# A change to a kernel

A Trainium2 kernel in Tile for eight cores. Each change is traced through the code before it is run; then its result is given, and at the end why.

## The inputs

From the reference program:

~~~python
D_MODEL = 1024
BATCH = 1
SEQ = 1024
DEPTH = 1
CHUNK = 64
D_MIX = D_MODEL
D_HGRN = D_MIX // 2
D_CONV = D_MIX - D_HGRN
HGRN_HEAD_DIM = 128
HGRN_HEADS = D_HGRN // HGRN_HEAD_DIM
CONV_WIDTH = 3
CONV_GROUPS = 8
EPS = 1e-6
IN_COLS = 4 * D_HGRN + 4 * D_CONV
kernel_name = "hgrn2_shortconv_parallel_hybrid"
_drawn_inputs = setup_float32
def setup_float32(seed: int = 0) -> dict:
    key = jax.random.key(0)
    ks = jax.random.split(key, 9)
    f32 = jnp.float32
    x = jax.random.normal(ks[0], (BATCH, SEQ, D_MODEL), f32)
    norm_gain = 1.0 + 0.02 * jax.random.normal(ks[1], (DEPTH, D_MODEL), f32)
    w_in = jax.random.normal(ks[2], (DEPTH, D_MODEL, IN_COLS), f32) * D_MODEL ** -0.5
    lb_logits = 1.0 + 0.1 * jax.random.normal(ks[3], (DEPTH + 1, D_HGRN), f32)
    conv_w = jax.random.normal(ks[4], (DEPTH, CONV_WIDTH, D_CONV), f32) * CONV_WIDTH ** -0.5
    hgrn_norm_gain = 1.0 + 0.02 * jax.random.normal(ks[5], (DEPTH, D_HGRN), f32)
    conv_norm_gain = 1.0 + 0.02 * jax.random.normal(ks[6], (DEPTH, D_CONV), f32)
    w_out = jax.random.normal(ks[7], (DEPTH, D_MIX, D_MODEL), f32) * D_MIX ** -0.5
    final_norm_gain = 1.0 + 0.02 * jax.random.normal(ks[8], (D_MODEL,), f32)
    return {"x": x, "norm_gain": norm_gain, "w_in": w_in, "lb_logits": lb_logits,
            "conv_w": conv_w, "hgrn_norm_gain": hgrn_norm_gain,
            "conv_norm_gain": conv_norm_gain, "w_out": w_out,
            "final_norm_gain": final_norm_gain}
def setup_float32(seed=0):
    import zlib
    import numpy as np
    out = dict(_drawn_inputs(seed))
    spreads = {}
    factors = {}
    for name, (base, spread) in spreads.items():
        noise = np.random.default_rng([zlib.crc32(name.encode()), seed]).standard_normal(out[name].shape)
        drawn = base * np.exp(spread * noise) if base else spread * noise
        out[name] = __import__('jax').numpy.asarray(drawn.astype(out[name].dtype))
    for name, factor in factors.items():
        out[name] = (out[name] * factor).astype(out[name].dtype)
    return out
def setup_inputs():
    return {k: jnp.asarray(v).astype(jnp.bfloat16) for k, v in setup_float32(0).items()}
~~~

## The kernel

This version passes the check below.

~~~python
import ml_dtypes
import numpy as np
import concourse.bass as bass
import concourse.tile as tile
from concourse import mybir
from concourse.kernels.custom_comms.operand import DstId, remote_transfer
from concourse.libnrt import (
    TRN2_NUM_CORES_PER_NODE,
    PhysicalAddress,
    get_dma_mask_from_physical,
    logical_to_physical_core_id,
)
NODE = TRN2_NUM_CORES_PER_NODE
FP = mybir.dt.float32
BF = mybir.dt.bfloat16
ACT = mybir.ActivationFunctionType
ALU = mybir.AluOpType
P = 128
T = 512
EPS = 1e-6
def input_shard_spec():
    heads = ("core_b", "hbm")
    return {
        "x": (None, "core_a", None),
        "lb_logits": (None, heads),
        "conv_w": (None, None, heads),
        "hgrn_norm_gain": (None, heads),
        "conv_norm_gain": (None, heads),
    }
def _peer(node, lg, rank):
    src = logical_to_physical_core_id(lg, node, trn_type="TRN2")
    dst = logical_to_physical_core_id(lg - lg % 8 + rank, node, trn_type="TRN2")
    pa = PhysicalAddress.from_phys(dst)
    return DstId(rid=pa.rid, pnc=pa.pnc), get_dma_mask_from_physical(src, dst)
def _pick(mask, taken, n):
    free = [e for e in range(16) if (mask & ~taken) >> e & 1][:n]
    assert len(free) == n
    return sum(1 << e for e in free)
def kernel(tc: tile.TileContext, ins: dict, outs: list) -> None:
    nc = tc.nc
    x = ins["x"][0]
    w_in = ins["w_in"][0]
    w_out = ins["w_out"][0]
    out = outs[0][0]
    eye = np.eye(P, dtype=np.float32)
    s = np.arange(P)
    tri = (s[:, None] % 64 <= s[None, :64]).astype(np.float32)
    blk = (s[:, None] // 64 == s[None, :] // 64).astype(np.float32) / 64.0
    ctab = nc.inline_tensor(np.concatenate([eye, tri, blk], axis=1).astype(ml_dtypes.bfloat16), name="ctab")
    with (
        tc.sbuf_pool(name="sb", bufs=1) as sb,
        tc.psum_pool(name="ps", bufs=8) as ps,
    ):
        def bank(shape, dt=FP, name="bank"):
            return ps.tile(shape, dt, name=name, tag="bank")
        E = mybir.EngineType
        ms = tc.manual_schedule(engines={E.Activation, E.PE, E.DVE, E.Pool})
        ms.__enter__()
        nc.scalar.preload_act_table_set("silu_and_others")
        xt = []
        h_t = nc.tensor.partition_id() % 4
        for m in range(4):
            xm = sb.tile([P, 1024], BF, name=f"x{m}")
            nc.sync.dma_start(out=xm[:], in_=x[m * P : (m + 1) * P, :])
            xt.append(xm)
        rows = sb.tile([16, P], BF, name="rows")
        cst = sb.tile([P, 320], BF, name="cst")
        warm = sb.tile([P, T], BF, name="warm")
        nc.vector.memset(rows[:], 0.0)
        nc.vector.memset(warm[:], 0.0)
        nc.scalar.dma_start(out=cst[:], in_=ctab[:, :])
        nc.scalar.dma_start(out=rows[0:8, :], in_=ins["norm_gain"][0].rearrange("(r c) -> r c", c=P))
        nc.scalar.dma_start(out=rows[10:12, :], in_=ins["lb_logits"][:, :])
        nc.gpsimd.dma_start(out=rows[8:9, :], in_=ins["hgrn_norm_gain"][:, :])
        nc.gpsimd.dma_start(out=rows[9:10, :], in_=ins["conv_norm_gain"][:, :])
        nc.gpsimd.dma_start(out=rows[12:15, :], in_=ins["conv_w"][0])
        ident = cst[:, 0:128]
        tri2 = cst[:, 128:192]
        blkones = cst[:, 192:320]
        pid = nc.sync.partition_id()
        h_s = pid % 4
        col = dict(q=0, f=1, i=2, za=3, u=4, b=5, c=6, zb=7)
        w_v = w_in.rearrange("(k p) c -> p k c", p=P)
        W = {g: sb.tile([P, 8, P], BF, name=f"w_{g}") for g in col}
        def load_w(g):
            nc.sync.dma_start(out=W[g][:], in_=w_v[:, :, bass.ds(h_s * P + col[g] * 512, P)])
        for g in ("f", "i", "q", "u", "c"):
            load_w(g)
        wo = sb.tile([P, 8, 1024], BF, name="wo")
        def load_wo(which):
            for n in which:
                row = ((h_g + n % 4) % 4) * P + n // 4 * 512
                nc.gpsimd.dma_start(out=wo[:, n, :], in_=w_out[bass.ds(row, P), :])
        s_in = sb.tile([P, P + 2], BF, name="s_in")
        mix_in = [sb.tile([P, 3, P], BF, name=f"mix_in{i}") for i in range(2)]
        rb = sb.tile([P, 8, 1024], BF, name="rb")
        coll = tc.collective(
            replica_groups=[list(range(8))],
            shared_outs=[s_in[:], mix_in[0][:], mix_in[1][:], rb[:]],
            sems=13,
        )
        cc = coll.__enter__()
        sem_s = cc.sems[0]
        sem_m = cc.sems[1:3]
        sem_o = [None] + list(cc.sems[3:10])
        sem_h = [None] + list(cc.sems[10:13])
        def arms():
            for arm in tc.SwitchCoreId([mybir.EngineType.Pool], n=4 * NODE):
                yield arm.node_id_4 & 1, arm.logical, arm.logical % 8
        zero = sb.tile([P, P + 2], BF, name="zero")
        nc.gpsimd.memset(zero[:], 0.0)
        ones = sb.tile([P, P], BF, name="ones")
        nc.vector.memset(ones[:], 1.0 / P)
        unit = sb.tile([P, P], BF, name="unit")
        nc.vector.memset(unit[:], 1.0)
        nhalf = sb.tile([P, 1], FP, name="nhalf")
        nc.gpsimd.memset(nhalf[:], -0.5)
        epst = sb.tile([P, 1], FP, name="epst")
        nc.vector.memset(epst[:], EPS)
        reset = sb.tile([P, 2, P], BF, name="reset")
        nc.vector.memset(reset[:], 1.0)
        nc.vector.memset(reset[:, :, 0:1], 0.0)
        sc = sb.tile([P, 4, P], BF, name="sc")
        nc.vector.memset(sc[:], 0.0)
        par = sb.tile([P, 16], FP, name="par")
        lbd = sb.tile([P, 4], FP, name="lbd")
        nfb = sb.tile([P, 1], FP, name="nfb")
        gain_a, gain_b = par[:, 8:9], par[:, 9:10]
        fa, fb = lbd[:, 2:3], lbd[:, 3:4]
        cw = par[:, 12:15]
        hT = sb.tile([P, 8, T], BF, name="hT")
        ss = sb.tile([P, 8], FP, name="ss")
        rs = sb.tile([P, 4], FP, name="rs")
        diag = [sb.tile([P, P], BF, name=f"diag{m}") for m in range(4)]
        junk = [sb.tile([P, 1024], BF, name=f"junk{m}") for m in range(4)]
        wb = bank([P, T])
        def spin(n):
            for _ in range(n):
                nc.tensor.matmul(wb[:], warm[:, 0:P], warm[:], start=True, stop=True)
        spin(3)
        def stat_act(m, cut=640):
            nc.scalar.activation(junk[m][:, 0:cut], xt[m][:, 0:cut], ACT.Square, scale=1.0 / 32, accum_out=ss[:, m : m + 1])
        def stat_dve(m, cut=640):
            nc.vector.scalar_tensor_tensor(
                junk[m][:, cut:], xt[m][:, cut:], 1.0 / 1024, xt[m][:, cut:], ALU.mult, ALU.mult, accum_out=ss[:, m + 4 : m + 5])
        def stat_end(m):
            c = ss[:, m : m + 1]
            nc.vector.tensor_scalar(c, c, ss[:, m + 4 : m + 5], EPS, ALU.add, ALU.add)
            nc.gpsimd.tensor_tensor(rs[:, m : m + 1], c, nhalf[:], ALU.pow)
        def mkdiag(m):
            nc.vector.tensor_scalar(diag[m][:], ident, rs[:, m : m + 1], None, ALU.mult)
        pp = bank([P, 16], BF)
        def trans(tp, m):
            for k in range(8):
                nc.tensor.matmul(
                    tp[k // 2][:, k % 2, (m % 2) * P : (m % 2 + 1) * P], xt[m][:, k * P : (k + 1) * P], ident, start=True, stop=True)
        def evac_dve(pair, tp, j):
            sl = slice(pair * 256, (pair + 1) * 256)
            nc.vector.tensor_tensor(
                hT[:, 2 * j : 2 * j + 2, sl], tp[j][:], par[:, 2 * j : 2 * j + 2].unsqueeze(2).to_broadcast([P, 2, 256]), ALU.mult)
        def evac_act(pair, tp, j):
            sl = slice(pair * 256, (pair + 1) * 256)
            for i in range(2):
                k = 2 * j + i
                nc.scalar.activation(hT[:, k, sl], tp[j][:, i, :], ACT.Copy, scale=par[:, k : k + 1])
        th = sb.tile([P, T], FP, name="th")
        lf = sb.tile([P, T], FP, name="lf")
        kk = sb.tile([P, T], FP, name="kk")
        b = sb.tile([P, 4, P], FP, name="b")
        be = sb.tile([P, 4, P], FP, name="be")
        enb = sb.tile([P, T], FP, name="enb")
        eb = sb.tile([P, 4, P], FP, name="eb")
        kinv = sb.tile([P, T], BF, name="kinv")
        flat = lambda ap: ap.rearrange("p a c -> p (a c)")
        rsb = sb.tile([P, T], BF, name="rsb")
        tp0 = [bank([P, 2, 256]) for _ in range(4)]
        tp1 = [bank([P, 2, 256]) for _ in range(4)]
        for m in range(2):
            stat_act(m)
            stat_dve(m)
            stat_end(m)
            trans(tp0, m)
        nc.tensor.transpose(pp[:], rows[:], cst[0:16, 0:16])
        stat_act(2)
        stat_dve(2)
        nc.vector.tensor_copy(par[:], pp[:])
        evac_dve(0, tp0, 0)
        evac_act(0, tp0, 2)
        stat_end(2)
        evac_dve(0, tp0, 1)
        evac_act(0, tp0, 3)
        trans(tp1, 2)
        trans(tp1, 3)
        evac_dve(1, tp1, 0)
        evac_act(1, tp1, 2)
        stat_dve(3, 448)
        stat_act(3, 448)
        mkdiag(0)
        mkdiag(1)
        stat_end(3)
        evac_act(1, tp1, 3)
        evac_dve(1, tp1, 1)
        h_g = nc.gpsimd.partition_id() % 4
        mkdiag(2)
        rs_ps = [bank([P, 256]) for _ in range(2)]
        f_ps = [bank([P, 256]) for _ in range(2)]
        korder = [0, 1, 4, 5, 6, 7, 2, 3]
        def proj_f(hf, ks=korder):
            for k in ks:
                nc.tensor.matmul(f_ps[hf][:], W["f"][:, k, :], hT[:, k, hf * 256 : (hf + 1) * 256], start=(k == 0), stop=(k == 3))
        def rs_rows(hf):
            for m in (2 * hf, 2 * hf + 1):
                nc.tensor.matmul(rs_ps[hf][:, (m % 2) * P : (m % 2 + 1) * P], unit[:], diag[m][:], start=True, stop=True)
        def tanh_f(hf):
            sl = slice(hf * 256, (hf + 1) * 256)
            nc.vector.tensor_tensor(th[:, sl], f_ps[hf][:], rsb[:, sl], ALU.mult)
            nc.scalar.activation(th[:, sl], th[:, sl], ACT.Tanh, scale=0.5)
        def save_rs(hf):
            nc.scalar.copy(rsb[:, hf * 256 : (hf + 1) * 256], rs_ps[hf][:])
        v_ps = bank([P, 4, P])
        def proj_v(ms_, ks=range(8)):
            for m in ms_:
                for k in ks:
                    nc.tensor.matmul(v_ps[:, m, :], hT[:, k, m * P : (m + 1) * P], W["i"][:, k, :], start=(k == 0), stop=(k == 7))
        proj_f(0)
        proj_f(1, korder[:4])
        rs_rows(0)
        proj_f(1, korder[4:])
        save_rs(0)
        mkdiag(3)
        rs_rows(1)
        save_rs(1)
        proj_v(range(4))
        tanh_f(0)
        tanh_f(1)
        nc.vector.tensor_sub(lbd[:, 0:1], par[:, 10:11], par[:, 11:12])
        nc.scalar.activation(lbd[:, 1:2], lbd[:, 0:1], ACT.Tanh, scale=0.5)
        nc.vector.tensor_scalar(lbd[:, 2:3], lbd[:, 1:2], 0.25, 0.75, ALU.mult, ALU.add)
        nc.vector.tensor_scalar(lbd[:, 3:4], lbd[:, 1:2], -0.25, 0.25, ALU.mult, ALU.add)
        nc.vector.tensor_scalar(nfb[:], fb, -1.0, None, ALU.mult)
        for g in ("b", "za", "zb"):
            load_w(g)
        xr = sb.tile([P, 1024], BF, name="xr")
        nc.sync.dma_start(out=xr[:], in_=x[bass.ds(h_s * P, P), :])
        fg = sb.tile([P, 1024], BF, name="fg")
        nc.sync.dma_start(out=fg[:], in_=ins["final_norm_gain"][None, :].to_broadcast([P, 1024]))
        hn = sb.tile([P, 8, T], BF, name="hn")
        for k in range(4):
            nc.gpsimd.tensor_tensor(hn[:, k, :], hT[:, k, :], rsb[:], ALU.mult)
        load_wo([0, 4])
        def proj_k(acc, g, ks, rhs):
            for k in ks:
                nc.tensor.matmul(acc, W[g][:, k, :], rhs(k), start=(k == 0), stop=(k == 7))
        def raw(k):
            return hT[:, k, :]
        def full(k):
            return hn[:, k, :]
        nc.scalar.preload_act_table_set("natural_log_exp_and_others")
        halves = [(slice(h * 256, (h + 1) * 256), slice(2 * h, 2 * h + 2)) for h in range(2)]
        for sl, s2 in halves:
            nc.scalar.activation(lf[:, sl], th[:, sl], ACT.Ln, bias=fa, scale=fb)
            nc.vector.tensor_scalar(kk[:, sl], th[:, sl], nfb[:], fb, ALU.mult, ALU.add)
        def norm_dve(k):
            nc.vector.tensor_tensor(hn[:, k, :], hT[:, k, :], rsb[:], ALU.mult)
        norm_dve(4)
        v = sb.tile([P, 4, P], BF, name="v")
        def save_v(ms_):
            for m in ms_:
                nc.scalar.activation(v[:, m, :], v_ps[:, m, :], ACT.Copy, scale=rs[:, m : m + 1])
        save_v(range(2))
        q_ps = bank([P, T])
        proj_k(q_ps[:], "q", range(8), raw)
        for sl, s2 in halves:
            nc.vector.tensor_tensor_scan(flat(b[:, s2, :]), flat(reset[:]), lf[:, sl], 0.0, ALU.mult, ALU.add)
            nc.vector.tensor_tensor(be[:, s2, :], b[:, s2, :], b[:, s2, 63:64].to_broadcast([P, 2, P]), ALU.subtract)
        norm_dve(5)
        for sl, s2 in halves:
            nc.scalar.activation(enb[:, sl], flat(be[:, s2, :]), ACT.Exp, scale=-1.0)
            nc.vector.tensor_mul(kinv[:, sl], kk[:, sl], enb[:, sl])
            if s2.start == 0:
                save_v([2])
        nc.scalar.activation(flat(eb[:]), flat(be[:]), ACT.Exp)
        norm_dve(6)
        norm_dve(7)
        e63 = sb.tile([P, 4], FP, name="e63")
        nc.scalar.activation(e63[:], b[:, :, 63], ACT.Exp)
        save_v([3])
        u_p = bank([P, T])
        proj_k(u_p[:], "u", range(8), raw)
        kT_ps = bank([P, 4, P], BF)
        for m in range(4):
            nc.tensor.transpose(kT_ps[:, m, :], kinv[:, m * P : (m + 1) * P], ident)
        c_p = bank([P, T])
        def proj_c(ks):
            for k in ks:
                nc.tensor.matmul(c_p[:], W["c"][:, k, :], hn[:, k, :], start=(k == 4), stop=(k == 3))
        proj_c([4, 5, 0])
        kT = sb.tile([P, 4, P], BF, name="kT")
        nc.scalar.copy(kT[:], kT_ps[:])
        us = sb.tile([P, T], BF, name="us")
        ur = sb.tile([P, T], FP, name="ur")
        nc.scalar.copy(ur[:], u_p[:])
        nc.gpsimd.tensor_tensor(us[:], ur[:], rsb[:], ALU.mult)
        ebr = sb.tile([P, T], FP, name="ebr")
        nc.vector.tensor_mul(ebr[:], flat(eb[:]), rsb[:])
        qd = sb.tile([P, 4, P], BF, name="qd")
        nc.vector.tensor_mul(flat(qd[:]), q_ps[:], ebr[:])
        G = sb.tile([P, 4], FP, name="G")
        nc.vector.tensor_mul(G[:, 0:3], eb[:, 0:3, 127], e63[:, 1:4])
        up = bank([P, 4, P])
        for m in range(4):
            nc.tensor.matmul(up[:, m, :], kT[:, m, :], v[:, m, :], start=True, stop=True)
        proj_c([1, 6, 7, 2, 3])
        X = [None]
        t0 = sb.tile([P, P], FP, name="t0")
        nc.vector.tensor_copy(t0[:], up[:, 0, :])
        tcur = t0[:]
        pf = sb.tile([P, 4], FP, name="pf")
        nc.gpsimd.tensor_copy(pf[:, 0:1], e63[:, 0:1])
        for m in range(3):
            xm = sb.tile([P, P], BF, name=f"X{m + 1}")
            tn = sb.tile([P, P], FP, name=f"t{m + 1}")
            nc.vector.scalar_tensor_tensor(tn[:], tcur, G[:, m : m + 1], up[:, m + 1, :], ALU.mult, ALU.add)
            nc.scalar.activation(xm[:], tcur, ACT.Copy, scale=G[:, m : m + 1])
            X.append(xm)
            tcur = tn[:]
            nc.gpsimd.tensor_tensor(pf[:, m + 1 : m + 2], pf[:, m : m + 1], G[:, m : m + 1], ALU.mult)
        s_end = sb.tile([P, P + 2], BF, name="s_end")
        nc.vector.tensor_mul(s_end[:, P:], c_p[:, T - 2 :], us[:, T - 2 :])
        nc.vector.tensor_scalar(s_end[:, 0:P], tcur, eb[:, 3, 127:128], None, ALU.mult)
        for node, lg, r in arms():
            dst, mask = _peer(node, lg, r ^ 4)
            cc.remote_dma_fused([remote_transfer(
                dst_ids=[dst], dma_engine_mask=_pick(mask, 0, 8), remote_sem=sem_s.sem,
                src=s_end[:] if r < 4 else zero[:], dst=s_in[:])])
        cc.wait_inc(sem_s, 8, acquire=[s_in[:]])
        sd_ps = bank([P, 4, 64])
        sf_ps = bank([64, 4, 64])
        for m in range(4):
            lo, hi = kinv[:, m * P : m * P + 64], kinv[:, m * P + 64 : (m + 1) * P]
            nc.tensor.matmul(sd_ps[0:64, m, :], lo, qd[:, m, 0:64], start=True, stop=True)
            nc.tensor.matmul(sd_ps[64:128, m, :], hi, qd[:, m, 64:], start=True, stop=True)
            nc.tensor.matmul(sf_ps[:, m, :], lo, qd[:, m, 64:], start=True, stop=True)
        nc.scalar.copy(sc[0:64, :, 64:], sf_ps[:])
        cu = sb.tile([P, T + 2], BF, name="cu")
        qf = sb.tile([P, 4, P], BF, name="qf")
        nc.gpsimd.tensor_tensor(qf[:], qd[:], pf[:].unsqueeze(2).to_broadcast([P, 4, P]), ALU.mult)
        load_wo([1, 2, 3, 5, 6, 7])
        nc.vector.tensor_mul(cu[:, 2:], c_p[:], us[:])
        y1 = sb.tile([P, T], FP, name="y1")
        nc.scalar.activation(y1[:], cu[:, 2:], ACT.Copy, scale=cw[:, 2:3])
        for lo in (0, 64):
            part = slice(lo, lo + 64)
            nc.vector.tensor_tensor(
                sc[part, :, part], sd_ps[part], tri2[part].unsqueeze(1).to_broadcast([64, 4, 64]), ALU.mult)
        y2 = sb.tile([P, T], FP, name="y2")
        y3 = sb.tile([P, T], FP, name="y3")
        def tap(i, c0, c1):
            src, dst = ((y2, y3), (y1, y2))[i]
            nc.vector.scalar_tensor_tensor(
                dst[:, c0:c1], cu[:, i + c0 : i + c1], cw[:, i : i + 1], src[:, c0:c1], ALU.mult, ALU.add)
        tap(1, 2, T)
        nc.scalar.copy(cu[:, 0:2], s_in[:, P:])
        tap(1, 0, 2)
        tap(0, 0, T)
        t_b = bank([P, 12])
        t_p = [t_b[:, 0:4].rearrange("p (a c) -> p a c", c=1), t_b[:, 4:12].rearrange("p (a c) -> p a c", c=2)]
        b_p = bank([P, T])
        proj_k(b_p[:], "b", range(6), full)
        o_ps = bank([P, T])
        for m in range(4):
            nc.tensor.matmul(o_ps[:, m * P : (m + 1) * P], v[:, m, :], sc[:, m, :], start=(m == 0), stop=False, skip_group_check=True)
        for m in range(1, 4):
            nc.tensor.matmul(o_ps[:, m * P : (m + 1) * P], X[m][:], qd[:, m, :], start=False, stop=False, skip_group_check=True)
        nc.tensor.matmul(o_ps[:], s_in[:, 0:P], flat(qf[:]), start=False, stop=True, skip_group_check=True)
        proj_k(b_p[:], "b", range(6, 8), full)
        sq_a = sb.tile([P, T], BF, name="sq_a")
        nc.scalar.activation(sq_a[:], o_ps[:], ACT.Square)
        yb = sb.tile([P, T], BF, name="yb")
        nc.vector.tensor_mul(yb[:], b_p[:], y3[:])
        sq_b = sb.tile([P, T], BF, name="sq_b")
        nc.vector.tensor_mul(sq_b[:], yb[:], yb[:])
        r_p = [bank([P, 4, P]) for _ in range(2)]
        za_p = bank([P, T])
        zb_p = [bank([P, 256]) for _ in range(2)]
        lt = [sb.tile([P, 4, g], FP, name=f"lt{g}") for g in (1, 2)]
        rt = sb.tile([P, 4, 2], BF, name="rt")
        rw = [sb.tile([P, 4, g, P // g], BF, name=f"rw{g}") for g in (1, 2)]
        og = sb.tile([P, T], FP, name="og")
        def means(ab):
            sq, col_ = ((sq_a, ones[:, 0:1]), (sq_b, blkones[:, 0:P:64]))[ab]
            for m in range(4):
                nc.tensor.matmul(t_p[ab][:, m, :], sq[:, m * P : (m + 1) * P], col_, start=True, stop=True)
            nc.scalar.activation(lt[ab][:], t_p[ab], ACT.Ln, bias=epst[:])
        def spread(ab):
            for m in range(4):
                nc.tensor.matmul(
                    r_p[ab][:, m, :], flat(rw[ab][:, m]), ident, start=(m == 0), stop=(m == 3), skip_group_check=True)
        def proj_zb(hf, ks):
            for k in ks:
                nc.tensor.matmul(
                    zb_p[hf][:], W["zb"][:, k, :], hn[:, k, hf * 256 : (hf + 1) * 256], start=(k == 0), stop=(k == 7))
        means(0)
        nc.scalar.activation(rw[0][:, :, 0, :], lt[0][:].to_broadcast([P, 4, P]), ACT.Exp, scale=-0.5)
        proj_k(za_p[:], "za", range(4), full)
        spread(0)
        nc.scalar.activation(og[:], o_ps[:], ACT.Copy, scale=gain_a)
        means(1)
        nc.scalar.activation(rt[:], lt[1][:], ACT.Exp, scale=-0.5)
        nc.scalar.preload_act_table_set("silu_and_others")
        cols = [slice(n * 256, (n + 1) * 256) for n in range(4)]
        acc = [o_ps[:, cols[0]], b_p[:, cols[0]], r_p[0][:, 0:2, :].rearrange("p a c -> p (a c)")]
        def residual(n):
            nc.vector.tensor_copy(acc[n], xr[:, cols[n]])
        residual(1)
        residual(0)
        nc.vector.tensor_copy(rw[1][:], rt[:].unsqueeze(3).to_broadcast([P, 4, 2, 64]))
        proj_k(za_p[:], "za", range(4, 8), full)
        proj_zb(0, range(2))
        spread(1)
        proj_zb(0, range(2, 8))
        proj_zb(1, range(8))
        on = [sb.tile([P, T], BF, name=f"on{ab}") for ab in range(2)]
        sz_b = sb.tile([P, T], BF, name="sz_b")
        mix = [sb.tile([P, T], BF, name=f"mix{h}") for h in range(2)]
        def send_mix(ab):
            for node, lg, r in arms():
                tr, taken = [], 0
                for slot in range(3):
                    j = (r - slot - 1) % 4
                    dst, mask = _peer(node, lg, (r & 4) + j)
                    m = _pick(mask, taken, 4)
                    taken |= m
                    tr.append(remote_transfer(
                        dst_ids=[dst], dma_engine_mask=m, remote_sem=sem_m[ab].sem,
                        src=mix[ab][:, j * P : (j + 1) * P], dst=mix_in[ab][:, slot, :]))
                cc.remote_dma_fused(tr)
        nc.vector.tensor_mul(on[0][:], og[:], flat(r_p[0][:]))
        residual(2)
        sz_a = sb.tile([P, T], BF, name="sz_a")
        for hf in range(2):
            sl = slice(hf * 256, (hf + 1) * 256)
            nc.scalar.activation(sz_a[:, sl], za_p[:, sl], ACT.Silu)
            nc.vector.tensor_mul(mix[0][:, sl], on[0][:, sl], sz_a[:, sl])
        nc.vector.scalar_tensor_tensor(on[1][:], yb[:], gain_b, flat(r_p[1][:]), ALU.mult, ALU.mult)
        send_mix(0)
        for hf in range(2):
            sl = slice(hf * 256, (hf + 1) * 256)
            nc.scalar.activation(sz_b[:, sl], zb_p[hf][:], ACT.Silu)
            nc.vector.tensor_mul(mix[1][:, sl], on[1][:, sl], sz_b[:, sl])
        send_mix(1)
        nc.scalar.preload_act_table_set("natural_log_exp_and_others")
        pid_a = nc.scalar.partition_id()
        for ab in range(2):
            cc.wait_inc(sem_m[ab], 12, acquire=[mix_in[ab][:]])
        y = sb.tile([P, 1024], BF, name="y")
        yss = sb.tile([P, 9], FP, name="yss")
        yj = sb.tile([P, 1024], BF, name="yj")
        yo = sb.tile([P, 1024], BF, name="yo")
        acc.append(bank([P, 256])[:])
        nc.tensor.matmul(acc[3], ident, xr[:, cols[3]], start=True, stop=False, skip_group_check=True)
        for ab in range(2):
            for a, c in zip(acc, cols):
                nc.tensor.matmul(a, mix[ab][:, bass.ds(h_t * P, P)], wo[:, 4 * ab, c], start=False, stop=False, skip_group_check=True)
        for a, c in zip(acc, cols):
            for h in range(3):
                nc.tensor.matmul(a, mix_in[0][:, h, :], wo[:, 1 + h, c], start=False, stop=False, skip_group_check=True)
        for n, (a, c) in enumerate(zip(acc, cols)):
            for h in range(3):
                nc.tensor.matmul(a, mix_in[1][:, h, :], wo[:, 5 + h, c], start=False, stop=(h == 2), skip_group_check=True)
            nc.scalar.activation(yj[:, c], a, ACT.Square, accum_out=yss[:, n : n + 1])
        def gain(n):
            nc.vector.tensor_tensor(y[:, cols[n]], acc[n], fg[:, cols[n]], ALU.mult)
        gain(0)
        nc.vector.tensor_scalar(yss[:, 4:5], yss[:, 0:1], 1.0 / 1024, EPS, ALU.mult, ALU.add)
        gain(1)
        for n in (1, 2):
            nc.vector.scalar_tensor_tensor(yss[:, 4 + n : 5 + n], yss[:, n : n + 1], 1.0 / 1024, yss[:, 3 + n : 4 + n], ALU.mult, ALU.add)
        gain(2)
        gain(3)
        nc.scalar.activation(yss[:, 7:8], yss[:, 3:4], ACT.Ln, scale=1.0 / 1024, bias=yss[:, 6:7])
        nc.scalar.activation(yss[:, 8:9], yss[:, 7:8], ACT.Exp, scale=-0.5)
        lr = [slice(0, 512), slice(512, 1024)]
        for c in lr:
            nc.vector.tensor_scalar(yo[:, c], y[:, c], yss[:, 8:9], None, ALU.mult)
        ms.__exit__(None, None, None)
        via = {6: 3, 7: 5}
        back = {3: 6, 5: 7}
        for node, lg, r in arms():
            if r == 0:
                for k in (1, 2, 3):
                    for c, sem in zip(lr, (sem_h[k], sem_o[k])):
                        cc.wait_inc(sem, 16, acquire=[rb[:, k, c]])
                for k in range(4, 8):
                    cc.wait_inc(sem_o[k], 16 if k == 6 else 8, acquire=[rb[:, k, :]])
            else:
                def send(to, n, src, slot, sem):
                    dst, mask = _peer(node, lg, to)
                    cc.remote_dma_fused([remote_transfer(
                        dst_ids=[dst], dma_engine_mask=_pick(mask, 0, n), remote_sem=sem.sem, src=src, dst=slot)])
                if r < 4:
                    for c, sem in zip(lr, (sem_h[r], sem_o[r])):
                        send(0, 16, yo[:, c], rb[:, r, c], sem)
                else:
                    send(via.get(r, 0), 16 if r == 7 else 8, yo[:], rb[:, r, :], sem_o[r])
                if r in back:
                    k = back[r]
                    cc.wait_inc(sem_o[k], 8 if r == 3 else 16, acquire=[rb[:, k, :]])
                    send(0, 16 if r == 3 else 8, rb[:, k, :], rb[:, k, :], sem_o[k])
        coll.__exit__(None, None, None)
        def store(eng, idx, k, c, src):
            eng.dma_start(out=out[k * P : (k + 1) * P, c], in_=src, cond=(idx == 0))
        full_row = slice(0, 1024)
        sp, act = (nc.sync, pid), (nc.scalar, pid_a)
        store(*sp, 0, lr[0], yo[:, lr[0]])
        store(*act, 0, lr[1], yo[:, lr[1]])
        for q, k, n in ((sp, 1, 0), (act, 1, 1), (sp, 2, 0), (act, 3, 0), (sp, 4, 2), (act, 2, 1), (sp, 3, 1), (act, 5, 2), (sp, 6, 2), (act, 7, 2)):
            c = (lr + [full_row])[n]
            store(*q, k, c, rb[:, k, c])
~~~

## The check

Each version is built for the chip and then run in the instruction-level simulator with its race detector on. The run must end, and the outputs must be finite and agree with the reference within bounds. A version can fail by a data race, a semaphore race, a deadlock, NaN or inf, wrong values, a read of memory that it has not written, or a refusal by the build. The simulator fills memory that was never written with NaN and refuses most reads of bytes that still belong to an earlier tile. Tile gives a tile its slot at its first write; tiles of one tag take their slots in the order in which the code first writes them, while other ready work may be reordered; a deadlock over slots is found when the kernel is built.

## Change 1, to the kernel above

~~~diff
--- before.py
+++ after.py
@@ -89,8 +89,8 @@
         wo = sb.tile([P, 8, 1024], BF, name="wo")
         def load_wo(which):
             for n in which:
-                row = ((h_g + n % 4) % 4) * P + n // 4 * 512
-                nc.gpsimd.dma_start(out=wo[:, n, :], in_=w_out[bass.ds(row, P), :])
+                row = ((h_s + n % 4) % 4) * P + n // 4 * 512
+                nc.sync.dma_start(out=wo[:, n, :], in_=w_out[bass.ds(row, P), :])
         s_in = sb.tile([P, P + 2], BF, name="s_in")
         mix_in = [sb.tile([P, 3, P], BF, name=f"mix_in{i}") for i in range(2)]
         rb = sb.tile([P, 8, 1024], BF, name="rb")
@@ -200,7 +200,6 @@
         stat_end(3)
         evac_act(1, tp1, 3)
         evac_dve(1, tp1, 1)
-        h_g = nc.gpsimd.partition_id() % 4
         mkdiag(2)
         rs_ps = [bank([P, 256]) for _ in range(2)]
         f_ps = [bank([P, 256]) for _ in range(2)]
@@ -245,7 +244,9 @@
         fg = sb.tile([P, 1024], BF, name="fg")
         nc.sync.dma_start(out=fg[:], in_=ins["final_norm_gain"][None, :].to_broadcast([P, 1024]))
         hn = sb.tile([P, 8, T], BF, name="hn")
-        for k in range(4):
+        rs2 = sb.tile([P, T], BF, name="rs2")
+        nc.gpsimd.tensor_tensor(rs2[:], rsb[:], rsb[:], ALU.mult)
+        for k in range(5):
             nc.gpsimd.tensor_tensor(hn[:, k, :], hT[:, k, :], rsb[:], ALU.mult)
         load_wo([0, 4])
         def proj_k(acc, g, ks, rhs):
@@ -262,7 +263,7 @@
             nc.vector.tensor_scalar(kk[:, sl], th[:, sl], nfb[:], fb, ALU.mult, ALU.add)
         def norm_dve(k):
             nc.vector.tensor_tensor(hn[:, k, :], hT[:, k, :], rsb[:], ALU.mult)
-        norm_dve(4)
+        norm_dve(5)
         v = sb.tile([P, 4, P], BF, name="v")
         def save_v(ms_):
             for m in ms_:
@@ -273,34 +274,32 @@
         for sl, s2 in halves:
             nc.vector.tensor_tensor_scan(flat(b[:, s2, :]), flat(reset[:]), lf[:, sl], 0.0, ALU.mult, ALU.add)
             nc.vector.tensor_tensor(be[:, s2, :], b[:, s2, :], b[:, s2, 63:64].to_broadcast([P, 2, P]), ALU.subtract)
-        norm_dve(5)
         for sl, s2 in halves:
             nc.scalar.activation(enb[:, sl], flat(be[:, s2, :]), ACT.Exp, scale=-1.0)
             nc.vector.tensor_mul(kinv[:, sl], kk[:, sl], enb[:, sl])
             if s2.start == 0:
                 save_v([2])
         nc.scalar.activation(flat(eb[:]), flat(be[:]), ACT.Exp)
-        norm_dve(6)
-        norm_dve(7)
         e63 = sb.tile([P, 4], FP, name="e63")
         nc.scalar.activation(e63[:], b[:, :, 63], ACT.Exp)
         save_v([3])
         u_p = bank([P, T])
         proj_k(u_p[:], "u", range(8), raw)
+        c_p = bank([P, T])
+        def proj_c(ks):
+            for k in ks:
+                nc.tensor.matmul(c_p[:], W["c"][:, k, :], hT[:, k, :], start=(k == 0), stop=(k == 7))
+        proj_c(range(1))
         kT_ps = bank([P, 4, P], BF)
         for m in range(4):
             nc.tensor.transpose(kT_ps[:, m, :], kinv[:, m * P : (m + 1) * P], ident)
-        c_p = bank([P, T])
-        def proj_c(ks):
-            for k in ks:
-                nc.tensor.matmul(c_p[:], W["c"][:, k, :], hn[:, k, :], start=(k == 4), stop=(k == 3))
-        proj_c([4, 5, 0])
+        proj_c(range(1, 4))
         kT = sb.tile([P, 4, P], BF, name="kT")
         nc.scalar.copy(kT[:], kT_ps[:])
         us = sb.tile([P, T], BF, name="us")
         ur = sb.tile([P, T], FP, name="ur")
         nc.scalar.copy(ur[:], u_p[:])
-        nc.gpsimd.tensor_tensor(us[:], ur[:], rsb[:], ALU.mult)
+        nc.gpsimd.tensor_tensor(us[:], ur[:], rs2[:], ALU.mult)
         ebr = sb.tile([P, T], FP, name="ebr")
         nc.vector.tensor_mul(ebr[:], flat(eb[:]), rsb[:])
         qd = sb.tile([P, 4, P], BF, name="qd")
@@ -310,7 +309,7 @@
         up = bank([P, 4, P])
         for m in range(4):
             nc.tensor.matmul(up[:, m, :], kT[:, m, :], v[:, m, :], start=True, stop=True)
-        proj_c([1, 6, 7, 2, 3])
+        proj_c(range(4, 8))
         X = [None]
         t0 = sb.tile([P, P], FP, name="t0")
         nc.vector.tensor_copy(t0[:], up[:, 0, :])
@@ -345,35 +344,38 @@
         cu = sb.tile([P, T + 2], BF, name="cu")
         qf = sb.tile([P, 4, P], BF, name="qf")
         nc.gpsimd.tensor_tensor(qf[:], qd[:], pf[:].unsqueeze(2).to_broadcast([P, 4, P]), ALU.mult)
+        nc.gpsimd.memset(wo[:, 1, 0:1], 0.0)
         load_wo([1, 2, 3, 5, 6, 7])
-        nc.vector.tensor_mul(cu[:, 2:], c_p[:], us[:])
-        y1 = sb.tile([P, T], FP, name="y1")
-        nc.scalar.activation(y1[:], cu[:, 2:], ACT.Copy, scale=cw[:, 2:3])
         for lo in (0, 64):
             part = slice(lo, lo + 64)
             nc.vector.tensor_tensor(
                 sc[part, :, part], sd_ps[part], tri2[part].unsqueeze(1).to_broadcast([64, 4, 64]), ALU.mult)
+        nc.vector.tensor_mul(cu[:, 2:], c_p[:], us[:])
+        y1 = sb.tile([P, T], FP, name="y1")
+        nc.scalar.activation(y1[:], cu[:, 2:], ACT.Copy, scale=cw[:, 2:3])
         y2 = sb.tile([P, T], FP, name="y2")
         y3 = sb.tile([P, T], FP, name="y3")
         def tap(i, c0, c1):
             src, dst = ((y2, y3), (y1, y2))[i]
             nc.vector.scalar_tensor_tensor(
                 dst[:, c0:c1], cu[:, i + c0 : i + c1], cw[:, i : i + 1], src[:, c0:c1], ALU.mult, ALU.add)
+        norm_dve(6)
         tap(1, 2, T)
         nc.scalar.copy(cu[:, 0:2], s_in[:, P:])
         tap(1, 0, 2)
+        norm_dve(7)
         tap(0, 0, T)
         t_b = bank([P, 12])
         t_p = [t_b[:, 0:4].rearrange("p (a c) -> p a c", c=1), t_b[:, 4:12].rearrange("p (a c) -> p a c", c=2)]
         b_p = bank([P, T])
-        proj_k(b_p[:], "b", range(6), full)
+        proj_k(b_p[:], "b", range(4), full)
         o_ps = bank([P, T])
         for m in range(4):
             nc.tensor.matmul(o_ps[:, m * P : (m + 1) * P], v[:, m, :], sc[:, m, :], start=(m == 0), stop=False, skip_group_check=True)
         for m in range(1, 4):
             nc.tensor.matmul(o_ps[:, m * P : (m + 1) * P], X[m][:], qd[:, m, :], start=False, stop=False, skip_group_check=True)
         nc.tensor.matmul(o_ps[:], s_in[:, 0:P], flat(qf[:]), start=False, stop=True, skip_group_check=True)
-        proj_k(b_p[:], "b", range(6, 8), full)
+        proj_k(b_p[:], "b", range(4, 8), full)
         sq_a = sb.tile([P, T], BF, name="sq_a")
         nc.scalar.activation(sq_a[:], o_ps[:], ACT.Square)
         yb = sb.tile([P, T], BF, name="yb")
@@ -391,7 +393,6 @@
             sq, col_ = ((sq_a, ones[:, 0:1]), (sq_b, blkones[:, 0:P:64]))[ab]
             for m in range(4):
                 nc.tensor.matmul(t_p[ab][:, m, :], sq[:, m * P : (m + 1) * P], col_, start=True, stop=True)
-            nc.scalar.activation(lt[ab][:], t_p[ab], ACT.Ln, bias=epst[:])
         def spread(ab):
             for m in range(4):
                 nc.tensor.matmul(
@@ -400,27 +401,31 @@
             for k in ks:
                 nc.tensor.matmul(
                     zb_p[hf][:], W["zb"][:, k, :], hn[:, k, hf * 256 : (hf + 1) * 256], start=(k == 0), stop=(k == 7))
-        means(0)
-        nc.scalar.activation(rw[0][:, :, 0, :], lt[0][:].to_broadcast([P, 4, P]), ACT.Exp, scale=-0.5)
-        proj_k(za_p[:], "za", range(4), full)
-        spread(0)
-        nc.scalar.activation(og[:], o_ps[:], ACT.Copy, scale=gain_a)
-        means(1)
-        nc.scalar.activation(rt[:], lt[1][:], ACT.Exp, scale=-0.5)
-        nc.scalar.preload_act_table_set("silu_and_others")
         cols = [slice(n * 256, (n + 1) * 256) for n in range(4)]
         acc = [o_ps[:, cols[0]], b_p[:, cols[0]], r_p[0][:, 0:2, :].rearrange("p a c -> p (a c)")]
-        def residual(n):
-            nc.vector.tensor_copy(acc[n], xr[:, cols[n]])
-        residual(1)
-        residual(0)
+        def residual(copy, n):
+            copy(acc[n], xr[:, cols[n]])
+        means(0)
+        nc.scalar.activation(lt[0][:], t_p[0], ACT.Ln, bias=epst[:])
+        nc.scalar.activation(rw[0][:, :, 0, :], lt[0][:].to_broadcast([P, 4, P]), ACT.Exp, scale=-0.5)
+        nc.scalar.preload_act_table_set("silu_and_others")
+        nc.scalar.activation(og[:], o_ps[:], ACT.Copy, scale=gain_a)
+        residual(nc.scalar.copy, 0)
+        residual(nc.scalar.copy, 1)
+        proj_k(za_p[:], "za", range(3), full)
+        spread(0)
+        means(1)
+        nc.vector.tensor_scalar(lt[1][:], t_p[1], EPS, None, ALU.add)
+        nc.gpsimd.tensor_tensor(rt[:], lt[1][:], nhalf[:].unsqueeze(2).to_broadcast([P, 4, 2]), ALU.pow)
+        on = [sb.tile([P, T], BF, name=f"on{ab}") for ab in range(2)]
+        nc.vector.tensor_mul(on[0][:], og[:], flat(r_p[0][:]))
         nc.vector.tensor_copy(rw[1][:], rt[:].unsqueeze(3).to_broadcast([P, 4, 2, 64]))
-        proj_k(za_p[:], "za", range(4, 8), full)
+        residual(nc.vector.tensor_copy, 2)
+        proj_k(za_p[:], "za", range(3, 8), full)
         proj_zb(0, range(2))
         spread(1)
         proj_zb(0, range(2, 8))
         proj_zb(1, range(8))
-        on = [sb.tile([P, T], BF, name=f"on{ab}") for ab in range(2)]
         sz_b = sb.tile([P, T], BF, name="sz_b")
         mix = [sb.tile([P, T], BF, name=f"mix{h}") for h in range(2)]
         def send_mix(ab):
@@ -435,8 +440,6 @@
                         dst_ids=[dst], dma_engine_mask=m, remote_sem=sem_m[ab].sem,
                         src=mix[ab][:, j * P : (j + 1) * P], dst=mix_in[ab][:, slot, :]))
                 cc.remote_dma_fused(tr)
-        nc.vector.tensor_mul(on[0][:], og[:], flat(r_p[0][:]))
-        residual(2)
         sz_a = sb.tile([P, T], BF, name="sz_a")
         for hf in range(2):
             sl = slice(hf * 256, (hf + 1) * 256)
~~~

### Trace

1. The hunks, in the diff's order.
   - `load_wo`: moves from the gpsimd queue with `h_g` to the sync queue with `h_s`; touches `wo`, `w_out`.
   - The `h_g = ...` line goes.
   - New tile `rs2` [P,512] BF on Pool; the Pool `hn` loop covers k=0..4 instead of 0..3.
   - `norm_dve(5)` replaces `norm_dve(4)`; the old 5, 6, 7 calls go, and 6 and 7 return around the taps.
   - `c_p` is now fed from `hT`, starts at k=0 and stops at k=7, and is first written before `kT_ps`. `us` uses `rs2`.
   - `nc.gpsimd.memset(wo[:, 1, 0:1], 0.0)` is added; the `sc` masking moves ahead of `cu`.
   - `b_p` is split at 4 instead of 6.
   - `means` loses its Ln; residuals 0 and 1 go to ACT; `rt` comes from a Pool pow; `on` and `residual(2)` move up; the `za` split becomes 3 and 5.

2. `load_wo` indices. `row = ((h_s + n % 4) % 4) * P + n // 4 * 512`. With h_s=2: n=0 gives row 256, n=3 gives (5%4)*128=128, n=4 gives 256+512=768, n=7 gives 128+512=640. All are at most 896, and 128 rows fit in 1024. `h_s = pid % 4` is an SP value, defined before either call, and the DMA is issued on `nc.sync`, so value and engine agree. Does anything else use `h_g`? Its only reader was `load_wo`; the late matmuls use `h_t`. No cast is involved (BF to BF), and the Trainium skill's DMA page assigns plain loads to HWDGE. Closed.

3. The memset on `wo[:, 1, 0:1]`. Could the zero land after the loaded data? The memset precedes `load_wo([1, 2, 3, 5, 6, 7])` in program order and overlaps the bytes of n=1, so Tile records a write-after-write edge and that DMA waits for Pool. Bytes for n=0 and n=4 are disjoint. Could the wait close a cycle? SP waits for Pool past `cc.wait_inc(sem_s, 8, ...)`, `qf` and the memset. `qf` needs `qd` and `pf`, which need the q, f, i, u and c weights, loaded by earlier SP instructions that do not depend on this DMA. The peer's 8 increments come after its `s_end` (cores 0-3) or its `zero` (cores 4-7), and neither needs `wo[:, 1, :]`. SP may be reordered, but only consistently with these edges. No cycle.

4. `rs2`. Written by Pool as rsb*rsb after both `save_rs` calls; first read is `us` on Pool, `ur * rs2`. Both orders are tracked. Scale: `c_p` is now raw, carrying no rs; `u_p` is raw too. The product is c_raw * u_raw * rs², equal to the old (c_raw*rs)*(u_raw*rs). `s_end[:, P:]` uses the same `c_p` and `us`, so the two-column tail sent to the other half has the same scale. The square is rounded to BF once; the old path rounded `hn` and `us`. The growth is 1 KiB per partition, small.

5. `c_p` accumulation. Calls: range(1), range(1,4), range(4,8). Trips: k=0 start=True, k=1..6 neither, k=7 stop=True. All eight k occur once. Between them PE writes `kT_ps` and `up`; do these clear the bits? The PSUM page limits a clear to the bank and quadrants written, and these tiles are live together in other banks. `hT[:, k, :]` for all k was written by the four pairs of evacuations before. Closed.

6. Bank slots, 8 buffers, first writes in code order: wb; tp0 ×4; pp; tp1 ×4; f0; f1; rs0; rs1; v; q; u; c; kT; up; sd; sf; b; o; t; za; r0; zb0; r1; zb1; acc3.
   - At `c_p`: q and u are live; `v_ps` has its last read at `save_v([3])`, earlier. Then kT makes four.
   - At `up`: c remains, with q, u and kT already read. At sd and sf: c, sd, sf.
   - At `b_p`: c was read at `cu`, sd in the `sc` masking; all finished earlier in program order.
   - At `zb_p[1]`: b, o, t, za, r0, zb0, r1, zb1 = 8, exactly full with nothing older needed.
   - At acc3: t, za, r1, zb0 and zb1 are finished; b, o and r0 remain.
   A free slot exists at every first write, so no slot cycle.

7. `hn` writers against readers. Pool writes 0..4; DVE writes 5 early, then 6 before `tap(1, 2, T)` and 7 before `tap(0, 0, T)`. The first readers are `proj_k(b_p[:], "b", range(4), full)`, using 0..3, then range(4,8) after `o_ps`. All eight slices precede their reads in code order, and each is written exactly once. `za` and `zb` come later. `b_p` starts at k=0 and stops at k=7. Closed.

8. `sc` before `cu`. The diagonal blocks read `sd_ps` and write `sc[part, :, part]`; the `cu` line reads `c_p` and `us`. No shared bytes; `y1` still follows `cu`. The order on DVE changes nothing else.

9. ACT tables. After `sq_a`: Ln for `lt[0]`, Exp for `rw[0]`, then preload of the silu set, `og` Copy, two copies, later Silu. Does any Ln or Exp remain between this preload and the later natural_log preload? The `lt[1]` Ln and `rt` Exp are gone. The ScalarE page lists copy as filler in every set. Closed.

10. New `rt` path. `nc.vector.tensor_scalar(lt[1][:], t_p[1], EPS, None, ALU.add)` has one PSUM input and an SBUF output, both [P,4,2]. Pool then takes SBUF `lt[1]` and `nhalf` [P,1], unsqueezed to [P,1,1] and broadcast to [P,4,2]; both expanded dims have size 1. No PSUM operand reaches Pool. Result: (mean+eps)^-0.5, equal to exp(-0.5 ln(mean+eps)). `rw[1]` on DVE waits for it; nothing earlier on Pool depends on `rw[1]`. In `t_b`, the Ln read of `t_p[0]` precedes `means(1)`; Tile serializes two engines on one bank.

11. Residuals on ACT. `residual(nc.scalar.copy, 0)` writes `o_ps[:, 0:256]` as fp32. The earlier readers are `sq_a` and `og`, both on ACT and earlier. `residual(nc.scalar.copy, 1)` writes `b_p[:, 0:256]` after `yb` on DVE read it; the tracked edge crosses engines. Are the written bits set for the later start=False adds? `o_ps` started at m=0 and all four column blocks were then written; `b_p` was written over 512 columns. The PSUM page says ACT writes leave bits alone, so the output matmuls add to the residual. 4-byte writes satisfy the dtype rule.

12. `on[0]` and `residual(2)`. `on[0]` reads all of `r_p[0]` and `og`; `residual(2)` overwrites `r_p[0][:, 0:2, :]` afterwards on the same engine. `spread(0)` wrote all four blocks, so the bits are set. DVE waits for `spread(0)`, which waits for `rw[0]` from ACT; neither needs a later DVE instruction. `on` is defined before this use and its old definition is removed; `on[1]` is still written later. Each `za_p` k appears once: 0..2, then 3..7.

13. Weighing. No step leaves a fault. The riskiest new access is the Pool memset into `wo[:, 1, 0:1]` under a DMA on another queue, closed by the overlapping `load_wo([1, ...])` that follows it, which Tile must order. Next is the ACT write into `b_p`, closed by the edge from `yb`. A small residue remains for the double broadcast. The forecast is that this version passes.

Verdict before the run: it passes the check (chance of passing: 88 in 100).

### Result

The version passed the check.

## Why change 1 passed

A near version read memory that it had not written, or went out of bounds:

~~~text
concourse.bass_interp.WorkerFailure: Worker process crashed during simulation: 1 (exit code 1), 3 (exit code 1), 4 (exit code 1), 5 (exit code 1), 7 (exit code 1), 8 (exit code 1)
Worker 1 raised RuntimeError: Attempt to read data for sbuf tensor rw2_1028 (id: 89) accessed memory that's uninitialized
(The other workers' errors are in this exception's `raised`, and on stderr.)
~~~

From that version to this one:

~~~diff
--- before.py
+++ after.py
@@ -418,4 +418,8 @@
         nc.vector.tensor_scalar(lt[1][:], t_p[1], EPS, None, ALU.add)
         nc.gpsimd.tensor_tensor(rt[:], lt[1][:], nhalf[:].unsqueeze(2).to_broadcast([P, 4, 2]), ALU.pow)
+        on = [sb.tile([P, T], BF, name=f"on{ab}") for ab in range(2)]
+        nc.vector.tensor_mul(on[0][:], og[:], flat(r_p[0][:]))
+        nc.vector.tensor_copy(rw[1][:], rt[:].unsqueeze(3).to_broadcast([P, 4, 2, 64]))
+        residual(nc.vector.tensor_copy, 2)
         proj_k(za_p[:], "za", range(3, 8), full)
         proj_zb(0, range(2))
@@ -423,5 +427,4 @@
         proj_zb(0, range(2, 8))
         proj_zb(1, range(8))
-        on = [sb.tile([P, T], BF, name=f"on{ab}") for ab in range(2)]
         sz_b = sb.tile([P, T], BF, name="sz_b")
         mix = [sb.tile([P, T], BF, name=f"mix{h}") for h in range(2)]
@@ -438,7 +441,4 @@
                         src=mix[ab][:, j * P : (j + 1) * P], dst=mix_in[ab][:, slot, :]))
                 cc.remote_dma_fused(tr)
-        nc.vector.tensor_mul(on[0][:], og[:], flat(r_p[0][:]))
-        nc.vector.tensor_copy(rw[1][:], rt[:].unsqueeze(3).to_broadcast([P, 4, 2, 64]))
-        residual(nc.vector.tensor_copy, 2)
         sz_a = sb.tile([P, T], BF, name="sz_a")
         for hf in range(2):
~~~

The place that could most easily break is the column spread of the second norm. `spread(1)` makes PE read `flat(rw[1][:, m])`, and the only writer of `rw[1]` is the DVE copy `nc.vector.tensor_copy(rw[1][:], rt[:].unsqueeze(3)...)`. Here that copy stands after the Pool `pow` that writes `rt` and before `spread(1)`, so the read follows a write and Tile orders the two engines.

The near version had the same copy below the definition of `send_mix`, after `spread(1)` and all three `proj_zb` calls. Its message names `rw2_1028`. The list `name=f"rw{g}") for g in (1, 2)` gives `rw[1]` the name `rw2`, so this is that tile, and it was uninitialized when read. The message names no instruction; the reader is the `spread(1)` matmul, since the code has no other reader of `rw[1]`.

The rule comes from code order and the message: Tile derives a dependency from the accesses traced so far, so a later write gives an earlier read no data.

The move also keeps `on[0]` ahead of `residual(2)`, as it was in the near version; `residual(2)` overwrites the first two blocks of `r_p[0]`. Both stand on DVE in that order, so `on[0]` reads the old contents.

On a chip. No chip run of this version is shown, and a pass in the simulator leaves that open.

The trace in hindsight. The outcome was right, but no step tested the deciding order. Step 10 says `rw[1]` "on DVE waits for it", meaning `rt`, and step 12 covers `on[0]` and `residual(2)`; neither asks whether `rw[1]` is written before `spread(1)`. Step 13 ranks the `wo` memset first instead.

Step 3 is false in "SP waits for Pool past `cc.wait_inc(sem_s, 8, ...)`": that call by default executes nothing and holds no engine; later accesses of `s_in` wait. The step also names too many weights for `qd` and `pf`: by data they rest on q and f alone. Its finding of no cycle stands.

Step 6 is false in "= 8, exactly full": `t_b` has its last read in the `lt[1]` line, before `proj_zb`, so seven are live. The pass settles the double-broadcast doubt for build and simulator.

To carry over. When a change moves an engine's instructions past a helper call such as `spread(1)`, check for each tile the helper reads that its only writer still stands above the call in code order.
